# Hybrid network of windowed attention, gated linear attention, convolution and MLP

A Trainium2 kernel in Tile, and a series of changes to it. Each change is traced through the code, then its result is given.

The kernel keeps 512 tokens by 1024 features on chip. It splits the operands of the projection matmuls into a rounded high part and a remainder, so that three TensorE products per block recover the precision. Weights stream from HBM in slabs through the `w`, `wh` and `wl` tags, while ScalarE, with VectorE or GpSimd, splits them, and ScalarE and VectorE evict PSUM. Intermediate tiles rotate through the shared tags `t2` (14 slots) and `b8` (13 slots), and PSUM through `acc`, `s`, `tp`, `o` and `m`. The helper `weave` interleaves the projection matmuls with the attention and gated-attention generators. Between conflicting accesses of a tile, Tile adds semaphore waits unless an earlier wait already covers them, except between two TensorE instructions, which get queue order only, and a tile's slot is released once every instruction that accesses it has finished.

## The inputs

The reference program's inputs, by name, type and shape:

~~~text
x: float32 [1, 512, 1024]
norm_mix_pre: float32 [1, 1024]
w_in: float32 [1, 1024, 2336]
w_gate_up_fwd: float32 [1, 16, 256]
b_gate_fwd: float32 [1, 256]
w_gate_up_bwd: float32 [1, 16, 256]
b_gate_bwd: float32 [1, 256]
gla_norm: float32 [1, 128]
swa_sink: float32 [1, 8]
rel_bias: float32 [32, 8]
w_out: float32 [1, 1024, 1024]
norm_mix_post: float32 [1, 1024]
norm_mlp_pre: float32 [1, 1024]
w_up: float32 [1, 1024, 4096]
w_down: float32 [1, 4096, 1024]
norm_mlp_post: float32 [1, 1024]
pre_norm_2: float32 [2, 1024]
post_norm_2: float32 [2, 1024]
a_w_in_2: float32 [1, 1024, 2304]
a_sinks_2: float32 [1, 8]
b_pool_w_2: float32 [1, 4, 128, 128]
b_pool_scale_2: float32 [1, 512]
ab_w_out_2: float32 [1, 1024, 1024]
c_w_in_2: float32 [1, 1024, 3072]
c_dw_w_2: float32 [1, 31, 1, 1024]
c_dw_b_2: float32 [1, 1024]
c_ln_g_2: float32 [1, 1024]
c_ln_b_2: float32 [1, 1024]
c_w_out_2: float32 [1, 1024, 1024]
~~~

## The kernel

This version passes the check below. Parts that the changes do not touch are left out, as marked.

~~~python
from contextlib import ExitStack, contextmanager, nullcontext
import concourse.bass as bass
import concourse.tile as tile
from concourse import mybir
from concourse._compat import with_exitstack
F32 = mybir.dt.float32
F32R = mybir.dt.float32r
U32 = mybir.dt.uint32
AF = mybir.ActivationFunctionType
ALU = mybir.AluOpType
AX = mybir.AxisListType
PSUM = bass.MemoryType.PSUM
DRAM = bass.MemoryType.DRAM
T = 512
D = 1024
EPS = 1e-6
PARTS = ((0, 256), (256, 256))
PE_BLOCK, N_PE = 7, 16
LN_STEPS = 2
EARLY = 4
FULL, HA, HB = (0, 512), (0, 256), (256, 256)
CONV_AFTER = {0: ((0, *FULL, 31),), 1: ((1, *FULL, 0),), 2: ((2, *FULL, 6),), 3: ((3, *FULL, 0),), 4: ((4, *FULL, 31),), 5: ((5, *FULL, 0),), 6: (), 7: ()}
CONV_A = ((6, *HA, 31), (7, *HA, 0))
CONV_B = ((6, *HB, 31), (7, *HB, 0))
DONE = (0,1,2,3,4,5,6,7)
LO = [(0, 0)] * 12
POOL_LO = (1, 3)
LO_MLP = [(0, 0), (1, 1)]
LO_EVEN = [(1, 1), (1, 1)]
TP, PR = 14, 3
PRIO = 1000
PRIO2 = 2500
PRIO0 = 1000
C_IDENT, C_MF, C_MB, C_EDGE, C_SCAN = 0, 128, 256, 384, 448
C_CONST = 960
C_ALIBI = 2048
PSUM_BANKS = {"acc": 2, "s": 2, "tp": 2, "o": 1, "m": 1}
class Net:
    def __init__(self, ctx, tc):
        self.tc, self.nc = tc, tc.nc
        p = lambda name, bufs, **kw: ctx.enter_context(tc.tile_pool(name=name, bufs=bufs, **kw))
        self.const = p("const", 1)
        self.big = p("big", 13)
        self.wp = p("wp", 3)
        self.whp = p("whp", 4)
        self.tp = p("tp", TP)
        self.sqp = p("sqp", 2)
        self.prp = p("prp", PR)
        self.small = p("small", 4)
        self.dram = p("dram", 1, space=DRAM)
        self.psp = {t: p("ps_" + t, n, space=PSUM) for t, n in PSUM_BANKS.items()}
    def b8(self, dt=F32, name="b8"):
        return self.big.tile([128, 4, T], dt, tag="b8", name=name)
    def t2(self, shape=(128, T), dt=F32, name="t2"):
        return self.tp.tile(list(shape), dt, tag="t2", name=name)
    def ps(self, tag, shape=(128, T), name=None):
        return self.psp[tag].tile(list(shape), F32, tag=tag, name=name or "ps_" + tag)
    def xbuf(self):
        return Act([self.b8(F32R, "xh0"), self.b8(F32R, "xh1")], [self.b8(F32R, "xl0"), self.b8(F32R, "xl1")])
    def warm(self, func, after):
        with self.tc.issue_after(after.ins):
            self.nc.scalar.activation(out=self.idle, in_=self.eps, func=func)
    def split_into(self, hi, lo, src):
        nc = self.nc
        nc.scalar.activation(out=hi, in_=src, func=AF.Copy)
        nc.vector.tensor_tensor(out=lo, in0=src, in1=hi.bitcast(F32), op=ALU.subtract)
    def unit(self, loads, width=256, paired=False, dst=None, lo_eng=None, prio=PRIO):
        nc = self.nc
        ctx = self.tc.high_priority(prio) if prio else nullcontext()
        with ctx:
            n = 1024 // width
            raw = self.wp.tile([128, n, width], F32, tag="w", name="w")
            for d, src in loads(raw):
                nc.sync.dma_start(out=d, in_=src)
            if dst is None:
                dst = [(self.whp.tile([128, n, width], F32R, tag="wh", name="wh"),
                        self.whp.tile([128, n, width], F32R, tag="wl", name="wl"))]
            n //= len(dst)
            for d, (hi, lo) in enumerate(dst):
                rw = raw[:, d * n:(d + 1) * n]
                if paired:
                    split = lambda t, f: [t.rearrange(f, v=2, j=2)[:, :, :, i, :] for i in range(2)]
                    rv = split(rw, "p k (v j d) -> p k v j d")
                    hv, lv = (split(t, "p k (j v d) -> p k v j d") for t in (hi, lo))
                else:
                    rv, hv, lv = [rw], [hi], [lo]
                for r, h, l in zip(rv, hv, lv):
                    nc.scalar.activation(out=h, in_=r, func=AF.Copy)
                    (lo_eng or nc.vector).tensor_tensor(out=l, in0=r, in1=h.bitcast(F32), op=ALU.subtract)
        return [(hi[:, k, :], lo[:, k, :]) for hi, lo in dst for k in range(n)]
    def slab(self, *args, **kw):
        return [u for us in self.slab_steps(*args, **kw) for u in us]
    def slab_steps(self, w, c0, r0=0, width=256, rows="n", cols="n", dst=(None, None), lo=(0, 0), prio=PRIO):
        for kh in range(2):
            a = r0 + kh * 512
            def loads(raw, kh=kh, a=a):
                if rows == f"m{kh}":
                    for kv in range(2):
                        yield raw[kv * 64:(kv + 1) * 64], w[
                            a + kv * 256:a + (kv + 1) * 256, c0:c0 + width
                        ].rearrange("(j d) c -> d j c", d=64)
                elif cols == "p":
                    for kv in range(2):
                        yield raw[:, :, kv * 128:(kv + 1) * 128], w[
                            a:a + 512, c0 + kv * 256:c0 + kv * 256 + 128
                        ].rearrange("(k p) c -> p k c", p=128)
                else:
                    yield raw, w[a:a + 512, c0:c0 + width].rearrange("(k p) c -> p k c", p=128)
            yield self.unit(loads, width, cols == "p", dst[kh], self.nc.gpsimd if lo[kh] else None, prio)
    def fm(self, us, i, x, t0=0, nt=T, width=128, tag="acc"):
        nc = self.nc
        ps = self.ps(tag, [width, nt])
        n = 0
        for k, (hi, lo) in enumerate(us):
            xh, xl = x.hi(k, t0, nt), x.lo(k, t0, nt)
            for a, b in ((hi, xh), (hi, xl), (lo, xh)):
                nc.tensor.matmul(out=ps, lhsT=a[:, i * width:(i + 1) * width], rhs=b, start=n == 0, stop=n == 23)
                n += 1
        return ps
    def tm(self, us, x, tb, width=256):
        nc = self.nc
        ps = self.ps("acc", [128, width])
        n = 0
        for k, (hi, lo) in enumerate(us):
            xh, xl = x.hi(k, tb * 128, 128), x.lo(k, tb * 128, 128)
            for a, b in ((xh, hi), (xh, lo), (xl, hi)):
                nc.tensor.matmul(out=ps, lhsT=a, rhs=b, start=n == 0, stop=n == 23)
                n += 1
        return ps
class Act:
    def __init__(self, h, l):
        self.h, self.l = h, l
    def hi(self, k, t0=0, nt=T):
        return self.h[k // 4][:, k % 4, t0:t0 + nt]
    def lo(self, k, t0=0, nt=T):
        return self.l[k // 4][:, k % 4, t0:t0 + nt]
class InOrder:
    def __init__(self, tc):
        self.tc, self.last = tc, {}
    @contextmanager
    def __call__(self):
# ... lines 142 to 144 left out
        for ins in traced[n:]:
            if ins.engine not in (mybir.EngineType.DVE, mybir.EngineType.Activation):
                continue
            if ins.engine in self.last:
                self.tc.add_manual_dep(ins, self.last[ins.engine], mybir.DependencyInfo(
                    mybir.DependencyClass.NoSync, mybir.DependencyReason.DATA), reason="issue order")
            self.last[ins.engine] = ins.name
class Norm:
    def __init__(self, net, eng=None, tag="sq"):
        self.net, self.acc, self.seen = net, net.t2(name="nacc"), set()
        self.eng, self.tag = eng or net.nc.vector, tag
    def add(self, src, t0, nt):
        net, nc = self.net, self.net.nc
        acc = self.acc[:, t0:t0 + nt]
        first = [p for p in PARTS if t0 <= p[0] < t0 + nt and p not in self.seen]
        self.seen.update(first)
        if first:
            nc.scalar.activation(out=acc, in_=src, func=AF.Square)
        else:
            sq = net.sqp.tile([128, nt], F32, tag=self.tag, name="sq")
            nc.scalar.activation(out=sq, in_=src, func=AF.Square)
            self.eng.tensor_tensor(out=acc, in0=acc, in1=sq, op=ALU.add)
    def finish(self, t0, nt):
        st = colsum(self.net, [self.acc[:, t0:t0 + nt]], nt)
        return spread(self.net, rsqrt_cols(self.net, st, nt // 128, 1.0 / D), nt)
def colsum(net, srcs, nt, tag="m"):
    nc = net.nc
    n = nt // 128
    st = net.ps(tag, [128, n], name="st")
    for i in range(n):
        for j, src in enumerate(srcs):
            nc.tensor.matmul(out=st[:, i:i + 1], lhsT=src[:, i * 128:(i + 1) * 128], rhs=net.ones[:, 0:1],
                             start=j == 0, stop=j == len(srcs) - 1)
    return st
def rsqrt_cols(net, src, n, scale, tag="r"):
    nc = net.nc
    r = net.small.tile([128, n], F32, tag=f"{tag}{n}", name="r")
    for i, (d, s) in enumerate([(r[:, i:i + 1], s) for i, s in enumerate(src)] if isinstance(src, list) else [(r, src)]):
        net.last_root = nc.scalar.activation(out=d, in_=s, func=AF.Sqrt, scale=scale, bias=net.eps[:, 0:1])
    nc.vector.reciprocal(out=r, in_=r)
    return r
def spread(net, r, nt, tag="tp"):
    nc = net.nc
    rb = net.ps(tag, [128, nt], name="rb")
    for i in range(nt // 128):
        net.last = nc.tensor.matmul(out=rb[:, i * 128:(i + 1) * 128], lhsT=r[:, i:i + 1].to_broadcast([128, 128]),
                         rhs=net.ident, start=True, stop=True)
    return rb
def attention(net, q, kt, v, bias, sink, nsink, span, done):
    nc = net.nc
    def scores(n, kv):
        kb0, kb1 = max(0, n - 1), min(3, n + 1) if span == 3 else n
        off = (kb0 - (n - 1)) * 128
        w = (kb1 - kb0 + 1) * 128
        r = slice(kv * 64, kv * 64 + 64)
        nm, den, es = (net.small.tile([128, 4], F32, tag=t, name=t) for t in ("nm", "den", "es"))
        ls = []
        for j in range(4):
            s = net.ps("s", [128, w])
            nc.tensor.matmul(out=s, lhsT=q[r, j, n * 128:(n + 1) * 128], rhs=kt[r, kb0 * 128:kb0 * 128 + w],
                             start=True, stop=True)
            l = net.t2([128, w], name="l")
            hd = kv * 4 + j
            nc.vector.tensor_tensor_reduce(out=l, in0=s, in1=bias[kv][:, j, off:off + w], scale=-1.0,
                                           scalar=nsink[:, hd:hd + 1], op0=ALU.add, op1=ALU.min,
                                           accum_out=nm[:, j:j + 1])
            nc.scalar.activation(out=l, in_=l, func=AF.Exp, scale=-1.0, bias=nm[:, j:j + 1],
                                 accum_out=den[:, j:j + 1])
            ls.append(l)
        nc.vector.tensor_tensor(out=es, in0=nm, in1=sink[:, kv * 4:kv * 4 + 4], op=ALU.add)
        nc.scalar.activation(out=es, in_=es, func=AF.Exp)
        return ls, den, es, kb0, w
    def sums(n, kv, o, st):
        ls, den, es, kb0, w = st
        r = slice(kv * 64, kv * 64 + 64)
        nc.vector.tensor_tensor(out=den, in0=den, in1=es, op=ALU.add)
        nc.vector.reciprocal(out=den, in_=den)
        for j in range(4):
            nc.vector.tensor_scalar(out=ls[j], in0=ls[j], scalar1=den[:, j:j + 1], scalar2=None, op0=ALU.mult)
        for i in range(w // 128):
            tps = net.ps("tp", [128, 4, 128])
            for j in range(4):
                nc.tensor.transpose(tps[:, j, :], ls[j][:, i * 128:(i + 1) * 128], net.ident)
            pt = net.t2([128, 4, 128], name="pt")
            if i % 2:
                nc.vector.tensor_copy(out=pt, in_=tps)
            else:
                nc.scalar.activation(out=pt, in_=tps, func=AF.Copy)
            nc.tensor.matmul(out=o[r, :], lhsT=v[:, kb0 + i, r], rhs=pt.rearrange("p j q -> p (j q)"),
                             start=i == 0, stop=i == w // 128 - 1)
    units = [(n, kv) for n in range(4) for kv in range(2)]
    st = scores(*units[0])
    yield
    o = None
    for i, (n, kv) in enumerate(units):
        nxt = scores(*units[i + 1]) if i < 7 else None
        yield
        if kv == 0:
            o = net.ps("o")
        sums(n, kv, o, st)
        if kv == 1:
            done(n, o.rearrange("p (j q) -> p j q", j=4))
        yield
        st = nxt
class Side:
    def __init__(self):
        self.q = []
    def add(self, gen):
        self.q.append(gen)
    def step(self, n=1):
        while n > 0 and self.q:
            try:
                next(self.q[0])
                n -= 1
            except StopIteration:
                self.q.pop(0)
    def drain(self):
        self.step(1 << 30)
def weave(main, side, per):
    due = 0.0
    for step in main:
        step()
        due += per
        while due >= 1.0:
            next(side, None)
            due -= 1.0
    for _ in side:
        pass
@with_exitstack
def net_kernel(ctx: ExitStack, tc: tile.TileContext, a, consts, onehot, out):
    nc = tc.nc
    net = Net(ctx, tc)
    const, small = net.const, net.small
    sync, pool = nc.sync, nc.gpsimd
    al = slice(0, 128)
    cs = const.tile([128, C_CONST], F32, name="cs")
    x_t = [net.b8(name="x_t"), net.b8(name="x_t")]
    x_d = a["x"][0]
    xv = [x_t[tb // 2].rearrange("p a t -> p (a t)")[:, (tb % 2) * D:(tb % 2 + 1) * D] for tb in range(4)]
# ... lines 284 to 288 left out
    rows0 = net.t2([8, 128], name="rows0")
    sync.dma_start(out=cs[:, C_IDENT:C_IDENT + 128], in_=consts[:, C_IDENT:C_IDENT + 128])
    sync.dma_start(out=rows0, in_=names[0][1].rearrange("o (k p) -> (o k) p", p=128))
    w_in = a["w_in"][0]
    for tb in range(2):
        sync.dma_start(out=xv[tb], in_=x_d[tb * 128:(tb + 1) * 128, :])
    net.ident = cs[:, C_IDENT:C_IDENT + 128]
    mask_f = cs[:, C_MF:C_MF + 128].bitcast(U32).unsqueeze(1).to_broadcast([128, 4, 128])
    mask_b = cs[:, C_MB:C_MB + 128].bitcast(U32).unsqueeze(1).to_broadcast([128, 4, 128])
    scan_m = cs[:, C_SCAN:C_SCAN + T]
    edge = cs[:, C_EDGE:C_EDGE + 64].rearrange("p (g t) -> p g t", g=4)
    net.ones = const.tile([128, 2], F32, name="ones")
    nc.vector.memset(net.ones, 1.0)
    net.eps = const.tile([128, 1], F32, name="eps")
    nc.vector.memset(net.eps, EPS)
    net.idle = const.tile([128, 1], F32, name="idle")
    vec = const.tile([128, 96], F32, name="vec")
    col = {nm: i * 8 for i, (nm, _) in enumerate(names)}
    g = lambda nm, k: vec[:, col[nm] + k:col[nm] + k + 1]
    pscale = lambda k: vec[:, 80 + k:81 + k]
    gateb = lambda h: vec[:, 84 + h:85 + h]
    vps = net.ps("m", [128, 8], name="vps0")
    nc.tensor.transpose(vps, rows0, net.ident[0:8, 0:8])
    nc.vector.tensor_copy(out=vec[:, 0:8], in_=vps)
    bias_t = const.tile([128, 8 * 384], F32, name="bias_t")
    ss = const.tile([128, 4], F32, name="ss")
    X = net.xbuf()
    first = InOrder(tc)
    def turn(tbs, tags):
        xp = [net.ps(t, [128, 2, 256], name="xT") for t in tags]
        for i, tb in enumerate(tbs):
            for k in range(8):
                nc.tensor.transpose(xp[k // 2][:, k % 2, i * 128:(i + 1) * 128], xv[tb][:, k * 128:(k + 1) * 128],
                                    net.ident)
        return xp
    def halves(xp, j, t0):
        src, ks = xp[j], (2 * j, 2 * j + 1)
        for i, k in enumerate(ks):
            nc.scalar.activation(out=X.hi(k, t0, 256), in_=src[:, i, :], func=AF.Copy, scale=g("norm_mix_pre", k))
        for i, k in enumerate(ks):
            nc.vector.scalar_tensor_tensor(out=X.lo(k, t0, 256), in0=src[:, i, :], scalar=g("norm_mix_pre", k),
                                           in1=X.hi(k, t0, 256).bitcast(F32), op0=ALU.mult, op1=ALU.subtract)
    def squares(tb):
        nc.scalar.activation(out=bias_t[:, (tb % 3) * D:(tb % 3 + 1) * D], in_=xv[tb], func=AF.Square,
                             accum_out=ss[:, tb:tb + 1])
    with first():
        squares(0)
        squares(1)
    us_kv = net.slab(w_in, 2080, prio=0)
    rel = const.tile([33, 8], F32, name="rel")
    nc.vector.memset(rel, -1e30)
    sync.dma_start(out=rel[0:32, :], in_=a["rel_bias"])
    oh = net.t2([33, 512], name="oh")
    sync.dma_start(out=oh, in_=onehot)
    lps = net.ps("acc", [8, 512], name="lps")
    nc.tensor.matmul(out=lps, lhsT=rel, rhs=oh, start=True, stop=True)
    line = net.t2([8, 512], name="line")
    nc.vector.tensor_copy(out=line, in_=lps)
    line_d = net.dram.tile([8, 512], F32, name="line_d")
    pool.dma_start(out=line_d, in_=line)
    bias = [bias_t[:, kv * 1536:(kv + 1) * 1536].rearrange("p (j s) -> p j s", j=4) for kv in range(2)]
    for tb in range(2, 4):
        sync.dma_start(out=xv[tb], in_=x_d[tb * 128:(tb + 1) * 128, :])
    xp = turn((0, 1), ("tp", "tp", "o", "m"))
    for j in range(4):
        halves(xp, j, 0)
    xp = turn((2, 3), ("acc", "acc", "tp", "tp"))
    kv_ps = [net.fm(us_kv, i, X, 0, 256, tag="s") for i in range(2)]
    for j in range(4):
        halves(xp, j, 256)
    kv_ps += [net.fm(us_kv, i, X, 256, 256, tag=t) for i, t in enumerate(("o", "m"))]
    us_q = []
    for step in net.slab_steps(w_in, 1568, cols="p", prio=0):
        us_q += step
    squares(2)
    squares(3)
    ld = line_d[:]
    for kv in range(2):
        pool.dma_start(out=bias[kv], in_=bass.AP(ld.tensor, ld.offset + kv * 2048, [[1, 128], [512, 4], [1, 384]]))
    r0 = const.tile([128, 4], F32, name="r0")
    nc.scalar.activation(out=r0, in_=ss, func=AF.Sqrt, scale=1.0 / D, bias=net.eps[:, 0:1])
    nc.vector.reciprocal(out=r0, in_=r0)
    rbp = spread(net, r0, T)
    rb = net.t2(name="rb0")
    nc.scalar.activation(out=rb, in_=rbp, func=AF.Copy)
    rows = net.t2([88, 128], name="rows")
    for i, (nm, ap) in enumerate(names[1:]):
        pool.dma_start(out=rows[i * 8:(i + 1) * 8, :], in_=ap.rearrange("o (k p) -> (o k) p", p=128))
    pool.dma_start(out=rows[72:76, :], in_=a["b_pool_scale_2"][0:1, :].rearrange("o (k p) -> (o k) p", p=128))
    pool.dma_start(out=rows[76:80, 0:64], in_=a["b_gate_fwd"][0:1, :].rearrange("o (h p) -> (o h) p", p=64))
    pool.dma_start(out=rows[76:80, 64:128], in_=a["b_gate_bwd"][0:1, :].rearrange("o (h p) -> (o h) p", p=64))
    vps = net.ps("tp", [128, 80], name="vps")
    nc.tensor.transpose(vps, rows[0:80, :], net.ident[0:80, 0:80])
    nc.vector.tensor_copy(out=vec[:, 8:88], in_=vps)
    def sinks(ap, nm):
        s = const.tile([128, 8], F32, name=nm)
        pool.dma_start(out=s, in_=ap.to_broadcast([128, 8]))
        ns = const.tile([128, 8], F32, name=nm + "n")
        nc.vector.tensor_scalar(out=ns, in0=s, scalar1=-1.0, scalar2=None, op0=ALU.mult)
        return s, ns
    sink1, nsink1 = sinks(a["swa_sink"][0:1, :], "sk1")
    gnorm = const.tile([128, 128], F32, name="gnorm")
    pool.dma_start(out=gnorm, in_=a["gla_norm"][0:1, :].to_broadcast([128, 128]))
    taps = const.tile([128, 8, 32], F32, name="taps")
    wg = net.t2([32, 4, 128], name="wg")
    pool.memset(wg, 0.0)
    pool.dma_start(out=wg[0:16, :, 0:64], in_=a["w_gate_up_fwd"][0].rearrange("r (h d) -> r h d", h=4))
    last = pool.dma_start(out=wg[16:32, :, 64:128], in_=a["w_gate_up_bwd"][0].rearrange("r (h d) -> r h d", h=4))
    with tc.issue_after(last.ins):
        pool.dma_start(out=cs[:, 128:C_CONST], in_=consts[:, 128:C_CONST])
    def scaled(dst, ps, t0=0, nt=T, scale=None, mul=None):
        m = (mul if mul is not None else rb)[:, t0:t0 + nt]
        if scale is None:
            nc.vector.tensor_tensor(out=dst, in0=ps, in1=m, op=ALU.mult)
        else:
            nc.vector.scalar_tensor_tensor(out=dst, in0=ps, scalar=scale, in1=m, op0=ALU.mult, op1=ALU.mult)
    def v_tok(vt):
        vps = net.ps("tp", [128, 4, 128], name="vps")
        for tb in range(4):
            nc.tensor.transpose(vps[:, tb, :], vt[:, tb * 128:(tb + 1) * 128], net.ident)
        v = net.t2([128, 4, 128], name="vs")
        nc.scalar.activation(out=v, in_=vps, func=AF.Copy)
        return v
    kt, vt = net.t2(name="kt"), net.t2(name="vt")
    for i, ps in enumerate(kv_ps):
        t0 = i // 2 * 256
        scaled((kt, vt)[i % 2][:, t0:t0 + 256], ps, t0, 256)
    q = net.b8(name="q_s")
    back = lambda t: t.rearrange("p (n c) -> p n c", c=128)
    for sl in range(2):
        us = us_q if sl == 0 else net.slab(w_in, 1568 + 128, cols="p")
        for j in range(2):
            ps = net.fm(us, j, X)
            nc.vector.scalar_tensor_tensor(out=back(q[:, sl * 2 + j, :])[:, :, ::-1], in0=back(ps), scalar=0.125,
                                           in1=back(rb), op0=ALU.mult, op1=ALU.mult)
    v = v_tok(vt)
    M = net.xbuf()
    def done1(n, o):
        tt = slice(n * 128, n * 128 + 128)
        o = o[:, :, ::-1]
        nc.scalar.activation(out=M.h[1][:, :, tt], in_=o, func=AF.Copy)
        nc.vector.tensor_tensor(out=M.l[1][:, :, tt], in0=o, in1=M.h[1][:, :, tt].bitcast(F32), op=ALU.subtract)
    q_g, k_g, b_g = net.b8(name="q_g"), net.b8(name="k_g"), net.b8(name="b_g")
    dec = const.tile([128, 4, 8], F32, name="dec")
    def gates():
        with tc.high_priority(PRIO):
            zraw = net.wp.tile([128, 8, 32], F32, tag="w", name="zraw")
            sync.dma_start(out=zraw, in_=w_in[:, 1536:1568].rearrange("(k p) c -> p k c", p=128))
            zh = net.whp.tile([128, 8, 32], F32R, tag="wh", name="zh")
            zl = net.whp.tile([128, 8, 32], F32R, tag="wl", name="zl")
            net.split_into(zh, zl, zraw)
        zu = [(zh[:, k, :], zl[:, k, :]) for k in range(8)]
        z = net.t2([32, T], name="z")
        nc.vector.tensor_tensor(out=z, in0=net.fm(zu, 0, X, width=32), in1=rb[0:32, :], op=ALU.mult)
        es = []
        for h in range(4):
            gp = net.ps(("tp", "tp", "m", "o")[h], name="gp")
            nc.tensor.matmul(out=gp, lhsT=wg[:, h, :], rhs=z, start=True, stop=True)
            e = net.t2(name="e")
            nc.scalar.activation(out=e, in_=gp, func=AF.Abs, bias=gateb(h))
            nc.vector.tensor_scalar(out=b_g[:, h, :], in0=gp, scalar1=gateb(h), scalar2=0.0, op0=ALU.add, op1=ALU.min)
            es.append(e)
        for e in es:
            nc.scalar.activation(out=e, in_=e, func=AF.Exp, scale=-1.0)
        for e in es:
            nc.scalar.activation(out=e, in_=e, func=AF.Ln, bias=1.0)
        for h in range(4):
            b = b_g[:, h, :]
            nc.vector.tensor_tensor(out=es[h], in0=b, in1=es[h], op=ALU.subtract)
            for rr, st_ in ((slice(0, 64), 1), (slice(64, 128), -1)):
                nc.vector.tensor_tensor_scan(out=b[rr, ::st_], data0=scan_m[rr], data1=es[h][rr, ::st_], initial=0.0,
                                             op0=ALU.mult, op1=ALU.add)
    def qk(c0, dst, scale):
        us = []
        def block(j):
            if not us:
                us.extend(net.slab(w_in, c0))
            ps = net.fm(us, j, X)
            t = net.t2(name="qk")
            scaled(t, ps, scale=scale)
            for i in range(2):
                for o in range(2):
                    nc.scalar.activation(out=dst[o * 64:o * 64 + 64, 2 * j + i, :], in_=t[i * 64:i * 64 + 64, :],
                                         func=AF.Copy)
        return [lambda j=j: block(j) for j in range(2)]
    main = [gates] + qk(256, k_g, None) + qk(0, q_g, 0.125)
    weave(main, attention(net, q, kt, v, bias, sink1, nsink1, 3, done1), 3.4)
    va = net.b8(name="va")
    ga = net.b8(name="ga")
    o_g = net.b8(name="o_g")
    oss = const.tile([128, 16], F32, name="oss")
    am = [net.t2([128, 4, 128], name=f"am{d}") for d in range(2)]
    Sh = [net.t2([128, 4, 128], name=f"S{i}") for i in range(2)]
    S = lambda rr, c: Sh[c // 4][rr, c % 4, :]
    for t in am + Sh:
        pool.memset(t, 0.0)
    chunks = lambda t: t.rearrange("p (c t) -> p c t", c=8)
    def gla():
        hs = {}
        def decays(h):
            b = b_g[:, h, :]
            b3 = chunks(b)
            d_ = dec[:, h, :]
            nc.scalar.activation(out=d_[0:64, :], in_=b3[0:64, :, 63], func=AF.Exp, scale=1.0 / 16)
            nc.scalar.activation(out=d_[64:128, :], in_=b3[64:128, :, 0], func=AF.Exp, scale=1.0 / 16)
            ki, qd, ks = net.t2(name="ki"), net.t2(name="qd"), net.t2(name="ks")
            nc.scalar.activation(out=ki, in_=b, func=AF.Exp, scale=-1.0 / 16)
            nc.scalar.activation(out=qd, in_=b, func=AF.Exp, scale=1.0 / 16)
            nc.vector.tensor_tensor(out=ki, in0=ki, in1=k_g[:, h, :], op=ALU.mult)
            nc.vector.tensor_tensor(out=ks.rearrange("p (c t) -> p c t", c=8), in0=chunks(ki),
                                    in1=d_.unsqueeze(2).to_broadcast([128, 8, 64]), op=ALU.mult)
            nc.vector.tensor_tensor(out=qd, in0=qd, in1=q_g[:, h, :], op=ALU.mult)
            kps = net.ps("tp", [128, 4, 128], name="kps")
            for tb in range(4):
                nc.tensor.transpose(kps[:, tb, :], ks[:, tb * 128:(tb + 1) * 128], net.ident)
            kst = net.t2([128, 4, 128], name="kst")
            nc.scalar.activation(out=kst, in_=kps, func=AF.Copy)
            hs[h] = ki, qd, kst
        def states(h):
# ... lines 508 to 510 left out
            for hf in range(2):
                dp = net.ps("s", [128, 4, 128], name="dp")
                for i in range(4):
                    c = i * 2 + hf
                    rr = slice((c % 2) * 64, (c % 2) * 64 + 64)
                    nc.tensor.matmul(out=dp[:, i, :], lhsT=kst[rr, c // 2, :], rhs=va[rr, c // 2, h * 128:(h + 1) * 128],
                                     start=True, stop=True)
                ds.append(dp)
            for step in range(7):
                for lo_, c, d in ((0, step, 1), (64, 7 - step, -1)):
                    rr = slice(lo_, lo_ + 64)
                    src = ds[c % 2][rr, c // 2, :]
                    if step == 0:
                        nc.scalar.activation(out=S(rr, c + d), in_=src, func=AF.Copy)
                    else:
                        nc.vector.scalar_tensor_tensor(out=S(rr, c + d), in0=S(rr, c), scalar=d_[rr, c:c + 1],
                                                       in1=src, op0=ALU.mult, op1=ALU.add)
            for d, mask in enumerate((mask_f, mask_b)):
                rr = slice(d * 64, d * 64 + 64)
                ap_ = net.ps("tp", [128, 4, 128], name="ap")
                for tb in range(4):
                    tt = slice(tb * 128, tb * 128 + 128)
                    nc.tensor.matmul(out=ap_[:, tb, :], lhsT=ki[rr, tt], rhs=qd[rr, tt], start=True, stop=True)
                nc.vector.copy_predicated(out=am[d], mask=mask, data=ap_)
        def outs(h):
            ki, qd, kst = hs.pop(h)
            vh = lambda tb: va[:, tb, h * 128:(h + 1) * 128]
            op_ = net.ps("o", [128, 4, 128], name="op")
            for tb in range(4):
                nc.tensor.matmul(out=op_[:, tb, :], lhsT=am[0][:, tb, :], rhs=vh(tb), start=True, stop=False)
                nc.tensor.matmul(out=op_[:, tb, :], lhsT=am[1][:, tb, :], rhs=vh(tb), start=False, stop=False)
                for i in range(2):
                    c = tb * 2 + i
                    nc.tensor.matmul(out=op_[i * 64:i * 64 + 64, tb, :], lhsT=qd[:, c * 64:c * 64 + 64], rhs=S(al, c),
                                     start=False, stop=True)
            sq = net.t2([128, 4, 128], name="sqo")
            nc.scalar.activation(out=sq, in_=op_, func=AF.Square)
            nc.scalar.activation(out=o_g[:, h, :], in_=op_.rearrange("p a b -> p (a b)"), func=AF.Copy)
            nc.vector.tensor_reduce(out=oss[:, h * 4:h * 4 + 4], in_=sq, axis=AX.X, op=ALU.add)
        decays(0)
# ... lines 551 to 559 left out
    def tok(c0, dst, eng):
        us = []
        def block(tb):
            if not us:
                us.extend(net.slab(w_in, c0))
            ps = net.tm(us, X, tb)
            nc.scalar.activation(out=dst(tb), in_=ps, func=AF.Copy, scale=r0[:, tb:tb + 1])
        return [lambda tb=tb: block(tb) for tb in range(4)]
    cols = lambda t, i: lambda tb: t[:, tb, i * 256:(i + 1) * 256]
    gla_side = gla()
    for step in tok(512, cols(va, 0), 0):
        step()
    weave(tok(768, cols(va, 1), 0) + tok(1024, cols(ga, 0), 0) + tok(1280, cols(ga, 1), 0), gla_side, 1.1)
    for tb in range(4):
        gt = ga[:, tb, :]
        nc.scalar.activation(out=gt, in_=gt, func=AF.Silu)
        gv = gt.rearrange("p (h d) -> p h d", h=4)
        pool.tensor_tensor(out=gv, in0=gv, in1=gnorm.unsqueeze(1).to_broadcast([128, 4, 128]), op=ALU.mult)
    ro = rsqrt_cols(net, oss, 16, 1.0 / 128)
    for h in range(4):
        tp = net.ps("tp", name="otp")
        for tb in range(4):
            ov = o_g[:, h, tb * 128:(tb + 1) * 128]
            nc.vector.scalar_tensor_tensor(out=ov, in0=ov, scalar=ro[:, h * 4 + tb:h * 4 + tb + 1],
                                           in1=ga[:, tb, h * 128:(h + 1) * 128], op0=ALU.mult, op1=ALU.mult)
            nc.tensor.transpose(tp[:, tb * 128:(tb + 1) * 128], ov, net.ident)
        net.split_into(M.hi(h), M.lo(h), tp)
    H = [net.b8(name="h"), net.b8(name="h")]
    class Post:
        def __init__(self, gpost, gpre, scaled=False, folded=True):
            self.gpost, self.gpre, self.scaled, self.folded = gpost, gpre, scaled, folded
            self.order = InOrder(tc)
            self.y = [net.b8(name="y"), net.b8(name="y")]
            self.norm = self.X = self.rb = None
        def yb(self, k, t0, nt):
            return self.y[k // 4][:, k % 4, t0:t0 + nt]
        def sq(self, src, t0, nt):
            if self.norm is None:
                self.norm = Norm(net)
            self.norm.add(src, t0, nt)
        def take(self, k, ps, t0, nt):
            nc.scalar.activation(out=self.yb(k, t0, nt), in_=ps, func=AF.Copy, scale=g(self.gpost, k))
            self.sq(ps, t0, nt)
        def finish(self, t0, nt):
            if self.X is None:
                self.X = net.xbuf()
                if not self.scaled:
                    self.rb = net.t2(name="rbs")
            X, order = self.X, self.order
            pair = lambda t, j: t[j // 2][:, (j % 2) * 2:(j % 2) * 2 + 2, t0:t0 + nt]
            acc = net.t2([128, 2, nt], name="nacc2")
            rb = self.norm.finish(t0, nt)
# ... lines 612 to 620 left out
            def add_h(j, eng):
                eng.tensor_tensor(out=pair(H, j), in0=pair(self.y, j), in1=pair(H, j), op=ALU.add)
            def hi(j):
                for k in (j * 2, j * 2 + 1):
                    nc.scalar.activation(out=X.hi(k, t0, nt), in_=H[k // 4][:, k % 4, t0:t0 + nt], func=AF.Copy,
                                         scale=g(self.gpre, k))
            def lo(j):
                for k in (j * 2, j * 2 + 1):
                    nc.vector.scalar_tensor_tensor(out=X.lo(k, t0, nt), in0=H[k // 4][:, k % 4, t0:t0 + nt],
                                                   scalar=g(self.gpre, k), in1=X.hi(k, t0, nt).bitcast(F32),
                                                   op0=ALU.mult, op1=ALU.subtract)
            sqs = []
            sts = [net.ps(t, [128, 1], name="st") for t in ("s", "s")] if self.scaled else None
            def square(j):
                d = acc if not sqs else net.prp.tile([128, 2, nt], F32, tag="pr", name="sn")
                nc.scalar.activation(out=d, in_=pair(H, j), func=AF.Square)
                sqs.append(d)
            def gather(i):
                nc.vector.tensor_tensor(out=acc, in0=acc, in1=sqs[i], op=ALU.add)
# ... lines 640 to 710 left out
    A, B = PARTS
    LATE = [(k, None) for k in range(4)] + [(k, p) for p in PARTS for k in range(4, 8)]
    BOTH = [(k, p) for h in range(2) for p in PARTS for k in range(h * 4, h * 4 + 4)]
    def blocks(slab_of, order, x, sink, split, per=3):
        us = {}
        def get(s):
            if s not in us:
                us[s] = slab_of(s)
            return us[s]
# ... lines 720 to 726 left out
    def residual():
        for k in range(8):
            xk = net.t2([128, 4, 128], name="xk")
            sync.dma_start(out=xk, in_=x_d[:, k * 128:(k + 1) * 128].rearrange("(b p) c -> p b c", p=128))
            ps = net.ps("s", name="xT2")
            for tb in range(4):
                nc.tensor.transpose(ps[:, tb * 128:(tb + 1) * 128], xk[:, tb, :], net.ident)
            nc.scalar.activation(out=H[k // 4][:, k % 4, :], in_=ps, func=AF.Copy)
            yield
# ... lines 736 to 742 left out
    for gi in range(4):
        F = net.xbuf()
        def relu2(k, ps, t0, nt):
            v_ = net.t2([128, nt], name="v_")
            nc.vector.scalar_tensor_tensor(out=v_, in0=ps, scalar=0.0, in1=rb[:, t0:t0 + nt], op0=ALU.max, op1=ALU.mult)
            nc.scalar.activation(out=F.hi(k, t0, nt), in_=v_, func=AF.Square)
            pool.tensor_tensor(out=v_, in0=v_, in1=v_, op=ALU.mult)
            nc.vector.tensor_tensor(out=F.lo(k, t0, nt), in0=v_, in1=F.hi(k, t0, nt).bitcast(F32), op=ALU.subtract)
# ... lines 751 to 764 left out
            def take(k, ps, t0, nt):
                y = post.yb(k, t0, nt)
                nc.vector.tensor_tensor(out=y, in0=y, in1=ps, op=ALU.add)
                post.sq(y, t0, nt)
# ... lines 769 to 787 left out
    def put_a(tag, ps, t0, nt):
        if tag[0] == "g":
            sg = sga[:, tag[1], t0:t0 + nt]
            scaled(sg, ps, t0, nt)
            nc.scalar.activation(out=sg, in_=sg, func=AF.Silu)
        elif tag[0] == "q":
            scaled(q[:, tag[1], t0:t0 + nt], ps, t0, nt, scale=0.125)
        else:
            scaled({"k": kt, "v": vt}[tag[0]][:, t0:t0 + nt], ps, t0, nt)
    def slab_a(s):
        return net.slab(wa, (768, 896, 512, 0, 128)[s], cols="n" if s == 2 else "p", lo=LO_EVEN[s] if s < 2 else (0, 0))
# ... lines 799 to 803 left out
    M = net.xbuf()
    def done2(n, o):
        tt = slice(n * 128, n * 128 + 128)
        y = net.t2([128, 4, 128], name="ya")
        nc.vector.tensor_tensor(out=y, in0=o, in1=sga[:, :, tt], op=ALU.mult)
        nc.scalar.activation(out=M.h[0][:, :, tt], in_=y, func=AF.Copy)
        nc.vector.tensor_tensor(out=M.l[0][:, :, tt], in0=y, in1=M.h[0][:, :, tt].bitcast(F32), op=ALU.subtract)
# ... lines 811 to 825 left out
    def gb_block(us, gq):
        if not us:
            us.extend(net.slab(wa, 1792 + (gq // 2) * 256))
        scaled(sgb[:, gq, :], net.fm(us, gq % 2, X))
# ... lines 830 to 850 left out
    X = post.X
    wc = a["c_w_in_2"][0]
    mean_w = const.tile([128, 128], F32, name="mean_w")
    nc.vector.memset(mean_w, 1.0 / D)
    mhalf = const.tile([128, 2], F32, name="mhalf")
# ... lines 856 to 859 left out
    def tap_range(k, t0, nt):
        lo_of = lambda s: max(s - t0, 0)
        src = lambda s: blk(gl, k)[:, t0 + lo_of(s) - s:t0 + nt - s]
        return lambda s: taps[:, k, 30 - s:31 - s], lo_of, src
    def conv_pe(k):
        _, z, src = tap_range(k, 0, T)
        cp = net.ps("o", name="cp")
        for s in range(N_PE):
            nc.tensor.matmul(out=cp[:, z(s):T], lhsT=diag[:, s], rhs=src(s), start=s == 0, stop=s == N_PE - 1)
        return cp
    queue = {}
    def note(key, ins):
        queue.setdefault(key, []).append(ins.ins)
        return ins
    def behind(*keys):
        st = ExitStack()
        for key in keys:
            for ins in queue.get(key, [])[-2:]:
                st.enter_context(tc.issue_after(ins))
        return st
    def conv(k, t0, nt, n_pool, cp=None):
# ... lines 881 to 883 left out
        for s in range(n_dve, 31):
# ... lines 885 to 892 left out
            pr = net.prp.tile([128, nt], F32, tag="pr", name="pr")
# ... lines 894 to 897 left out
        def add(s, out):
            return nc.vector.scalar_tensor_tensor(out=out, in0=src(s), scalar=tap(s), in1=cp[:, z(s):nt], op0=ALU.mult,
                                           op1=ALU.add)
# ... lines 901 to 917 left out
    def glu(usa, usb, i, k, parts):
        for t0, nt in parts:
            dst = blk(gl, k)[:, t0:t0 + nt]
            pb = net.fm(usb, i, X, t0, nt)
            pa = net.fm(usa, i, X, t0, nt)
            with tc.high_priority(PRIO):
                nc.scalar.activation(out=dst, in_=pb, func=AF.Sigmoid)
                nc.vector.tensor_tensor(out=dst, in0=pa, in1=dst, op=ALU.mult)
            side.step(5)
# ... lines 927 to 953 left out
    def wide(hf, u):
        if not hf:
            dst = None
        elif u < 2:
            dst = [(w8[:, u * 2 + d:u * 2 + d + 1], w2()) for d in range(2)]
        else:
            dst = [(w2(), w2()) for d in range(2)]
        ws[hf] += net.unit(lambda raw: [(raw, wl[u * 256:u * 256 + 256, hf * T:hf * T + T].rearrange(
            "(k p) c -> p k c", p=128))], T, dst=dst, prio=0)
# ... lines 963 to 968 left out
    Y = net.xbuf()
    def layer_norm(t0, nt):
# ... lines 971 to 978 left out
        for j in range(4):
# ... lines 980 to 982 left out
            sq = net.sqp.tile([128, 2, nt], F32, tag="sq", name="sn")
# ... lines 984 to 989 left out
        r = small.tile([128, nt // 128], F32, tag="rln", name="rln")
# ... lines 991 to 1006 left out
    ssq = const.tile([128, 4, 2], F32, name="ssq")
    def products(ps, tb, hf, k):
        xh, xl = Y.hi(k, tb * 128, 128), Y.lo(k, tb * 128, 128)
        hi, lo = ws[hf][k]
        for n, (a_, b_) in enumerate(((xh, hi), (xh, lo), (xl, hi))):
            nc.tensor.matmul(out=ps, lhsT=a_, rhs=b_, start=k == 0 and n == 0, stop=k == 7 and n == 2)
    def evict(ps, tb, hf):
        nc.vector.tensor_tensor(out=zt(tb)[:, hf * T:(hf + 1) * T], in0=ps, in1=gpost[:, hf * T:(hf + 1) * T], op=ALU.mult)
        sq = net.sqp.tile([128, T], F32, tag="sq", name="sq")
        nc.scalar.activation(out=sq, in_=ps, func=AF.Square, accum_out=ssq[:, tb, hf:hf + 1])
    def residual_out(tb):
        st = small.tile([128, 1], F32, tag="st1", name="st1")
# ... lines 1019 to 1058 left out
_INS = [
# ... lines 1060 to 1093 left out
def kernel(**inputs):
# ... lines 1095 to 1101 left out
    def put(name, arr):
        arr = _np.ascontiguousarray(arr)
        arrays[f"in_{name}_dram"] = arr
        return nc.dram_tensor(f"in_{name}_dram", arr.shape, _mybir.dt.from_np(arr.dtype), kind="ExternalInput").ap()
# ... lines 1106 to 1109 left out
    out = nc.dram_tensor("out_0_dram", (1, T, D), _mybir.dt.float32, kind="ExternalOutput").ap()
# ... lines 1111 to 1115 left out
~~~

## The check

Each version is built for the chip and then run in the instruction-level simulator with its race detector on. The run must end, and the outputs must be finite and agree with the reference within bounds. A version can fail by a data race (a PSUM bank conflict among them), a semaphore race, a deadlock, NaN or inf, wrong values, a read of memory that it has not written, or a refusal by the build. The simulator fills memory that was never written with NaN and refuses most reads of bytes that still belong to an earlier tile. Tile gives a tile its slot at its first write; tiles of one tag take their slots in the order in which the code first writes them, while other ready work may be reordered; a deadlock over slots is found when the kernel is built.

## Change 1, to the kernel above

~~~diff
--- before.py
+++ after.py
@@ -357,6 +357,24 @@
     for j in range(4):
         halves(xp, j, 256)
     kv_ps += [net.fm(us_kv, i, X, 256, 256, tag=t) for i, t in enumerate(("o", "m"))]
+    wg = net.t2([32, 4, 128], name="wg")
+    rowg = net.t2([8, 128], name="rowg")
+    pool.memset(wg, 0.0)
+    pool.dma_start(out=rowg[0:4, :], in_=a["b_pool_scale_2"][0:1, :].rearrange("o (k p) -> (o k) p", p=128))
+    for i, nm in enumerate(("fwd", "bwd")):
+        pool.dma_start(out=rowg[4:8, i * 64:i * 64 + 64], in_=a["b_gate_" + nm][0:1, :].rearrange("o (h p) -> (o h) p", p=64))
+        pool.dma_start(out=wg[i * 16:i * 16 + 16, :, i * 64:i * 64 + 64],
+                       in_=a["w_gate_up_" + nm][0].rearrange("r (h d) -> r h d", h=4))
+    pool.dma_start(out=cs[:, 128:C_CONST], in_=consts[:, 128:C_CONST])
+    vps = net.ps("acc", [128, 8], name="vpsg")
+    nc.tensor.transpose(vps, rowg, net.ident[0:8, 0:8])
+    nc.vector.tensor_copy(out=vec[:, 80:88], in_=vps)
+    with nullcontext():
+        zraw = net.wp.tile([128, 8, 32], F32, tag="w", name="zraw")
+        sync.dma_start(out=zraw, in_=w_in[:, 1536:1568].rearrange("(k p) c -> p k c", p=128))
+        zh = net.whp.tile([128, 8, 32], F32R, tag="wh", name="zh")
+        zl = net.whp.tile([128, 8, 32], F32R, tag="wl", name="zl")
+        net.split_into(zh, zl, zraw)
     us_q = []
     for step in net.slab_steps(w_in, 1568, cols="p", prio=0):
         us_q += step
~~~

The change adds, ahead of the `us_q` loads, loads of `wg`, `rowg`, `cs` and `zraw`, a transpose into `vec[:, 80:88]` and a split into `zh` and `zl`, keeping the later copies. Two things are to be checked: whether both writes of `cs[:, 128:C_CONST]` and `vec[:, 80:88]` are ordered with their readers, and whether `zh` and `zl` leave `wh` and `wl` slots for `us_q`.

Both DMAs into `cs[:, 128:C_CONST]` copy the same `consts` columns. The new copy fills `vec[:, 80:88]` from `rowg`; the later one, `vec[:, 8:88]`, takes those columns from `rows[72:80]`, loaded from the same inputs. The three DMAs into `rowg` cover all eight rows, so the transpose reads only written bytes. The Trainium skill's page "DMA: Bandwidth & Descriptors" says that a shared queue does not order two DMAs; here the tracked overlap does, with a completion wait. The printed readers, such as `gateb(h)` and `scan_m`, come after both writes in the code and wait for the second. Both places are ordered.

Tags `wh` and `wl` have four slots each, claimed by two `us_kv` units, the new pair, then two `us_q` units. `gates` binds its own `zh` and `zl`, so only `split_into` accesses the new pair, which is released after the subtraction. The `us_kv` units are released by the `kv_ps` matmuls, printed earlier and independent of `us_q`. The fifth claim therefore finds a slot.

Verdict: it passes the check.

Result: the version passed the check.

## Change 2, on top of change 1

~~~diff
--- before.py
+++ after.py
@@ -29,6 +29,7 @@
 LO_EVEN = [(1, 1), (1, 1)]
 TP, PR = 14, 3
 PRIO = 1000
+WV1 = 4.2
 PRIO2 = 2500
 PRIO0 = 1000
 C_IDENT, C_MF, C_MB, C_EDGE, C_SCAN = 0, 128, 256, 384, 448
@@ -389,15 +390,12 @@
     rbp = spread(net, r0, T)
     rb = net.t2(name="rb0")
     nc.scalar.activation(out=rb, in_=rbp, func=AF.Copy)
-    rows = net.t2([88, 128], name="rows")
+    rows = net.t2([72, 128], name="rows")
     for i, (nm, ap) in enumerate(names[1:]):
         pool.dma_start(out=rows[i * 8:(i + 1) * 8, :], in_=ap.rearrange("o (k p) -> (o k) p", p=128))
-    pool.dma_start(out=rows[72:76, :], in_=a["b_pool_scale_2"][0:1, :].rearrange("o (k p) -> (o k) p", p=128))
-    pool.dma_start(out=rows[76:80, 0:64], in_=a["b_gate_fwd"][0:1, :].rearrange("o (h p) -> (o h) p", p=64))
-    pool.dma_start(out=rows[76:80, 64:128], in_=a["b_gate_bwd"][0:1, :].rearrange("o (h p) -> (o h) p", p=64))
-    vps = net.ps("tp", [128, 80], name="vps")
-    nc.tensor.transpose(vps, rows[0:80, :], net.ident[0:80, 0:80])
-    nc.vector.tensor_copy(out=vec[:, 8:88], in_=vps)
+    vps = net.ps("tp", [128, 72], name="vps")
+    nc.tensor.transpose(vps, rows, net.ident[0:72, 0:72])
+    nc.vector.tensor_copy(out=vec[:, 8:80], in_=vps)
     def sinks(ap, nm):
         s = const.tile([128, 8], F32, name=nm)
         pool.dma_start(out=s, in_=ap.to_broadcast([128, 8]))
@@ -408,12 +406,6 @@
     gnorm = const.tile([128, 128], F32, name="gnorm")
     pool.dma_start(out=gnorm, in_=a["gla_norm"][0:1, :].to_broadcast([128, 128]))
     taps = const.tile([128, 8, 32], F32, name="taps")
-    wg = net.t2([32, 4, 128], name="wg")
-    pool.memset(wg, 0.0)
-    pool.dma_start(out=wg[0:16, :, 0:64], in_=a["w_gate_up_fwd"][0].rearrange("r (h d) -> r h d", h=4))
-    last = pool.dma_start(out=wg[16:32, :, 64:128], in_=a["w_gate_up_bwd"][0].rearrange("r (h d) -> r h d", h=4))
-    with tc.issue_after(last.ins):
-        pool.dma_start(out=cs[:, 128:C_CONST], in_=consts[:, 128:C_CONST])
     def scaled(dst, ps, t0=0, nt=T, scale=None, mul=None):
         m = (mul if mul is not None else rb)[:, t0:t0 + nt]
         if scale is None:
@@ -427,34 +419,9 @@
         v = net.t2([128, 4, 128], name="vs")
         nc.scalar.activation(out=v, in_=vps, func=AF.Copy)
         return v
-    kt, vt = net.t2(name="kt"), net.t2(name="vt")
-    for i, ps in enumerate(kv_ps):
-        t0 = i // 2 * 256
-        scaled((kt, vt)[i % 2][:, t0:t0 + 256], ps, t0, 256)
-    q = net.b8(name="q_s")
-    back = lambda t: t.rearrange("p (n c) -> p n c", c=128)
-    for sl in range(2):
-        us = us_q if sl == 0 else net.slab(w_in, 1568 + 128, cols="p")
-        for j in range(2):
-            ps = net.fm(us, j, X)
-            nc.vector.scalar_tensor_tensor(out=back(q[:, sl * 2 + j, :])[:, :, ::-1], in0=back(ps), scalar=0.125,
-                                           in1=back(rb), op0=ALU.mult, op1=ALU.mult)
-    v = v_tok(vt)
-    M = net.xbuf()
-    def done1(n, o):
-        tt = slice(n * 128, n * 128 + 128)
-        o = o[:, :, ::-1]
-        nc.scalar.activation(out=M.h[1][:, :, tt], in_=o, func=AF.Copy)
-        nc.vector.tensor_tensor(out=M.l[1][:, :, tt], in0=o, in1=M.h[1][:, :, tt].bitcast(F32), op=ALU.subtract)
     q_g, k_g, b_g = net.b8(name="q_g"), net.b8(name="k_g"), net.b8(name="b_g")
     dec = const.tile([128, 4, 8], F32, name="dec")
     def gates():
-        with tc.high_priority(PRIO):
-            zraw = net.wp.tile([128, 8, 32], F32, tag="w", name="zraw")
-            sync.dma_start(out=zraw, in_=w_in[:, 1536:1568].rearrange("(k p) c -> p k c", p=128))
-            zh = net.whp.tile([128, 8, 32], F32R, tag="wh", name="zh")
-            zl = net.whp.tile([128, 8, 32], F32R, tag="wl", name="zl")
-            net.split_into(zh, zl, zraw)
         zu = [(zh[:, k, :], zl[:, k, :]) for k in range(8)]
         z = net.t2([32, T], name="z")
         nc.vector.tensor_tensor(out=z, in0=net.fm(zu, 0, X, width=32), in1=rb[0:32, :], op=ALU.mult)
@@ -476,6 +443,26 @@
             for rr, st_ in ((slice(0, 64), 1), (slice(64, 128), -1)):
                 nc.vector.tensor_tensor_scan(out=b[rr, ::st_], data0=scan_m[rr], data1=es[h][rr, ::st_], initial=0.0,
                                              op0=ALU.mult, op1=ALU.add)
+    kt, vt = net.t2(name="kt"), net.t2(name="vt")
+    for i, ps in enumerate(kv_ps):
+        t0 = i // 2 * 256
+        scaled((kt, vt)[i % 2][:, t0:t0 + 256], ps, t0, 256)
+    gates()
+    q = net.b8(name="q_s")
+    back = lambda t: t.rearrange("p (n c) -> p n c", c=128)
+    for sl in range(2):
+        us = us_q if sl == 0 else net.slab(w_in, 1568 + 128, cols="p")
+        for j in range(2):
+            ps = net.fm(us, j, X)
+            nc.vector.scalar_tensor_tensor(out=back(q[:, sl * 2 + j, :])[:, :, ::-1], in0=back(ps), scalar=0.125,
+                                           in1=back(rb), op0=ALU.mult, op1=ALU.mult)
+    v = v_tok(vt)
+    M = net.xbuf()
+    def done1(n, o):
+        tt = slice(n * 128, n * 128 + 128)
+        o = o[:, :, ::-1]
+        nc.scalar.activation(out=M.h[1][:, :, tt], in_=o, func=AF.Copy)
+        nc.vector.tensor_tensor(out=M.l[1][:, :, tt], in0=o, in1=M.h[1][:, :, tt].bitcast(F32), op=ALU.subtract)
     def qk(c0, dst, scale):
         us = []
         def block(j):
@@ -489,8 +476,8 @@
                     nc.scalar.activation(out=dst[o * 64:o * 64 + 64, 2 * j + i, :], in_=t[i * 64:i * 64 + 64, :],
                                          func=AF.Copy)
         return [lambda j=j: block(j) for j in range(2)]
-    main = [gates] + qk(256, k_g, None) + qk(0, q_g, 0.125)
-    weave(main, attention(net, q, kt, v, bias, sink1, nsink1, 3, done1), 3.4)
+    main = qk(256, k_g, None) + qk(0, q_g, 0.125)
+    weave(main, attention(net, q, kt, v, bias, sink1, nsink1, 3, done1), WV1)
     va = net.b8(name="va")
     ga = net.b8(name="ga")
     o_g = net.b8(name="o_g")
~~~

The change drops the later loads of `wg`, `cs` and `zraw`, shortens `rows` to 72, calls `gates()` between the `kt`/`vt` evictions and `q`, and weaves at `WV1`. Two things are to be checked: whether `kv_ps` is fully read before `gates()` needs the `o` and `m` slots, and whether `zh` and `zl` can stay live past the `us_q` loads within the `wh` and `wl` slots.

`kv_ps` holds two tiles of tag `s`, then one of `o` and one of `m`. Their only reader is the `scaled` loop into `kt` and `vt`, which needs `rb` and two `t2` slots. `gates()` now follows that loop, so in `t2` the order is `rows0`, `oh`, `line`, `wg`, `rowg`, `rb0`, `rows`, `kt`, `vt`, `z` and four `e`: 14 claims on 14 slots. No eviction depends on anything in `gates`. The loop therefore empties `o` and `m`, and `gp` for `h` of 2 and 3 takes them.

Tag `wh`, like `wl`, has four slots, claimed by two `us_kv` units, `zh`, two `us_q` units, then two units of the slab at `1568 + 128`. The `kv_ps` matmuls free the `us_kv` pair, so `zh` and `us_q` occupy three slots and the slab's first unit the fourth. Its second unit waits for `net.fm(zu, 0, X, width=32)` or the `us_q` matmuls. Those come earlier in the code and need only `X`, loaded weights and `acc` banks with earlier evictions, so a slot comes free.

Verdict: it passes the check.

Result: the version passed the check.

## Change 3, to the kernel above

~~~diff
--- before.py
+++ after.py
@@ -458,6 +458,26 @@
             for rr, st_ in ((slice(0, 64), 1), (slice(64, 128), -1)):
                 nc.vector.tensor_tensor_scan(out=b[rr, ::st_], data0=scan_m[rr], data1=es[h][rr, ::st_], initial=0.0,
                                              op0=ALU.mult, op1=ALU.add)
+    gates()
+    kt, vt = net.t2(name="kt"), net.t2(name="vt")
+    for i, ps in enumerate(kv_ps):
+        t0 = i // 2 * 256
+        scaled((kt, vt)[i % 2][:, t0:t0 + 256], ps, t0, 256)
+    q = net.b8(name="q_s")
+    back = lambda t: t.rearrange("p (n c) -> p n c", c=128)
+    for sl in range(2):
+        us = us_q if sl == 0 else net.slab(w_in, 1568 + 128, cols="p")
+        for j in range(2):
+            ps = net.fm(us, j, X)
+            nc.vector.scalar_tensor_tensor(out=back(q[:, sl * 2 + j, :])[:, :, ::-1], in0=back(ps), scalar=0.125,
+                                           in1=back(rb), op0=ALU.mult, op1=ALU.mult)
+    v = v_tok(vt)
+    M = net.xbuf()
+    def done1(n, o):
+        tt = slice(n * 128, n * 128 + 128)
+        o = o[:, :, ::-1]
+        nc.scalar.activation(out=M.h[1][:, :, tt], in_=o, func=AF.Copy)
+        nc.vector.tensor_tensor(out=M.l[1][:, :, tt], in0=o, in1=M.h[1][:, :, tt].bitcast(F32), op=ALU.subtract)
     def qk(c0, dst, scale):
         us = []
         def block(j):
~~~

The change inserts a `gates()` call after its definition, then a second copy of the `kt`, `vt`, `q`, `v`, `M` and `done1` code, keeping the first copy and `gates` in `main`. Two things are to be checked: whether `us_q` can stay live to its second use within the `wh` and `wl` slots, and whether the second reads of `kv_ps` can finish before `gp` needs the `o` and `m` slots.

Claims on `wh` run: two `us_kv` units, two `us_q` units, two for the first slab at `1568 + 128`, `zh`, then two for the second slab. `us_q` keeps two of the four slots. The first slab's pair is freed by its own matmuls, and `zh` takes one. The second reading of `us_q` is written before the second slab, into a new `b8` tile, so its slots come free in turn. That place holds.

The tile `kv_ps[3]` sits in the only `m` bank and `kv_ps[2]` in the only `o` bank. The second `scaled` loop reads both again, so the first loop does not release them. The inserted `gates()` stands between the loops, and its `gp` for `h` of 2 needs `m`.

That bank waits for the second `vt` eviction. The second `kt` and `vt` follow the four `e` tiles in the first-write order of `t2`. The third `e` is first written by `AF.Abs` from that same `gp`. The circle is closed; `h` of 3 meets it through `o`.

Verdict: it deadlocks.

Result: the version deadlocked.

~~~text
DeadlockException: Deadlock detected!
Tile gp_565 (needed by I-566, InstMatmult from kernel.py::446) is waiting for a slot of tag 'm' of pool 'ps_m' (bufs=1); all of that tag's slots are held by ps_m_293.
Tile gp_570 (needed by I-571, InstMatmult from kernel.py::446) is waiting for a slot of tag 'o' of pool 'ps_o' (bufs=1); all of that tag's slots are held by ps_o_268.
Tile wh_1390 (needed by I-1392, InstActivation from kernel.py::88) is waiting for a slot of tag 'wh' (without tag= or offset=, a tile's tag is its name) of pool 'whp' (bufs=4); all of that tag's slots are held by wh_1144, wh_1150, wh_883, wh_889.
Tile w_1510 (needed by I-1511, InstDMACopy from kernel.py::74) is waiting for a slot of tag 'w' (without tag= or offset=, a tile's tag is its name) of pool 'wp' (bufs=3); all of that tag's slots are held by w_1388, w_1394, w_1504.
[cut]
~~~

## Change 4, on top of change 2

~~~diff
--- before.py
+++ after.py
@@ -422,6 +422,12 @@
     q_g, k_g, b_g = net.b8(name="q_g"), net.b8(name="k_g"), net.b8(name="b_g")
     dec = const.tile([128, 4, 8], F32, name="dec")
     def gates():
+        with tc.high_priority(PRIO):
+            zraw = net.wp.tile([128, 8, 32], F32, tag="w", name="zraw")
+            sync.dma_start(out=zraw, in_=w_in[:, 1536:1568].rearrange("(k p) c -> p k c", p=128))
+            zh = net.whp.tile([128, 8, 32], F32R, tag="wh", name="zh")
+            zl = net.whp.tile([128, 8, 32], F32R, tag="wl", name="zl")
+            net.split_into(zh, zl, zraw)
         zu = [(zh[:, k, :], zl[:, k, :]) for k in range(8)]
         z = net.t2([32, T], name="z")
         nc.vector.tensor_tensor(out=z, in0=net.fm(zu, 0, X, width=32), in1=rb[0:32, :], op=ALU.mult)
~~~

The change makes `gates()` load `zraw` and split it into its own `zh` and `zl` at high priority, while the earlier load and split remain. Two things are to be checked: whether the new `zraw`, `zh` and `zl` get slots of `w`, `wh` and `wl` beside `us_q`, and whether the earlier `zh` and `zl`, with no matmul reading them, still release theirs.

The raw tag `w` has three slots, claimed by two `us_kv` tiles, the early `zraw`, two `us_q` tiles, then the new `zraw`. Each is freed by its own split. In `wh` and `wl`, with four slots each, the order is two `us_kv` units, the early pair, two `us_q` units, the new pair, then the slab at `1568 + 128`. High priority does not change that order. The `kv_ps` matmuls free `us_kv`, so when `us_q` holds two slots, the new `zh` and `zl` have room. The slab's second unit can wait for the `zu` or `us_q` matmuls, which precede it in the code and do not depend on it.

Inside `gates`, `zh` and `zl` are now local names, and `zu` is built from them. The early pair's only accesses are in `split_into`: ScalarE writes `zh`, then VectorE reads it and writes `zl`. Release needs only a tile's recorded accesses, not a matmul. Once that subtraction is done, both early tiles give up their slots, one of each tag.

Verdict: it passes the check.

Result: the version passed the check.

## Change 5, on top of change 2

~~~diff
--- before.py
+++ after.py
@@ -443,6 +443,7 @@
             for rr, st_ in ((slice(0, 64), 1), (slice(64, 128), -1)):
                 nc.vector.tensor_tensor_scan(out=b[rr, ::st_], data0=scan_m[rr], data1=es[h][rr, ::st_], initial=0.0,
                                              op0=ALU.mult, op1=ALU.add)
+    gates()
     kt, vt = net.t2(name="kt"), net.t2(name="vt")
     for i, ps in enumerate(kv_ps):
         t0 = i // 2 * 256
~~~

The change adds a `gates()` call ahead of the `kt` and `vt` evictions, keeping the existing call after them. Two things are to be checked: whether `kv_ps` can be read into `kt` and `vt` before `gp` needs the `o` and `m` slots, given the first-write order of tag `t2`, and whether `wg`, `zh` and `zl` stay valid through the second call.

`kv_ps[2]` occupies the single `o` bank and `kv_ps[3]` the single `m` bank; both are released only by the `scaled` loop into `kt` and `vt`. The added `gates()` stands before that loop. Its `gp` tiles use `tp`, `tp`, `m`, `o`, so the first two proceed and the one for `h` of 2 waits for `m`.

Releasing `m` needs the second `vt` eviction. In tag `t2` the first writes now run `z`, four `e`, `kt`, `vt`. Twelve claims precede `kt`, so 14 slots suffice; order is what blocks. `kt` and `vt` cannot start until the third `e` is written, and `AF.Abs` writes it from the `gp` that is waiting for `m`. The circle closes, and `h` of 3 waits for `o` through `kt` likewise.

`wg`, `zh` and `zl` have readers in both calls, so they stay live through the second. In `wh`, `zh` and the two `us_q` units take three of four slots, so this place holds. The schedule still stops inside the first call.

Verdict: it deadlocks.

Result: the version deadlocked.

~~~text
DeadlockException: Deadlock detected!
Tile gp_429 (needed by I-430, InstMatmult from kernel.py::431) is waiting for a slot of tag 'm' of pool 'ps_m' (bufs=1); all of that tag's slots are held by ps_m_293.
Tile gp_434 (needed by I-435, InstMatmult from kernel.py::431) is waiting for a slot of tag 'o' of pool 'ps_o' (bufs=1); all of that tag's slots are held by ps_o_268.
Tile wh_1248 (needed by I-1250, InstActivation from kernel.py::89) is waiting for a slot of tag 'wh' (without tag= or offset=, a tile's tag is its name) of pool 'whp' (bufs=4); all of that tag's slots are held by wh_668, wh_674, wh_945, wh_951.
Tile w_1368 (needed by I-1369, InstDMACopy from kernel.py::75) is waiting for a slot of tag 'w' (without tag= or offset=, a tile's tag is its name) of pool 'wp' (bufs=3); all of that tag's slots are held by w_1246, w_1252, w_1362.
[cut]
~~~

## Change 6, to the kernel above

~~~diff
--- before.py
+++ after.py
@@ -371,15 +371,12 @@
     rbp = spread(net, r0, T)
     rb = net.t2(name="rb0")
     nc.scalar.activation(out=rb, in_=rbp, func=AF.Copy)
-    rows = net.t2([88, 128], name="rows")
+    rows = net.t2([72, 128], name="rows")
     for i, (nm, ap) in enumerate(names[1:]):
         pool.dma_start(out=rows[i * 8:(i + 1) * 8, :], in_=ap.rearrange("o (k p) -> (o k) p", p=128))
-    pool.dma_start(out=rows[72:76, :], in_=a["b_pool_scale_2"][0:1, :].rearrange("o (k p) -> (o k) p", p=128))
-    pool.dma_start(out=rows[76:80, 0:64], in_=a["b_gate_fwd"][0:1, :].rearrange("o (h p) -> (o h) p", p=64))
-    pool.dma_start(out=rows[76:80, 64:128], in_=a["b_gate_bwd"][0:1, :].rearrange("o (h p) -> (o h) p", p=64))
-    vps = net.ps("tp", [128, 80], name="vps")
-    nc.tensor.transpose(vps, rows[0:80, :], net.ident[0:80, 0:80])
-    nc.vector.tensor_copy(out=vec[:, 8:88], in_=vps)
+    vps = net.ps("tp", [128, 72], name="vps")
+    nc.tensor.transpose(vps, rows, net.ident[0:72, 0:72])
+    nc.vector.tensor_copy(out=vec[:, 8:80], in_=vps)
     def sinks(ap, nm):
         s = const.tile([128, 8], F32, name=nm)
         pool.dma_start(out=s, in_=ap.to_broadcast([128, 8]))
~~~

The change shortens `rows` to 72 partitions, removes the loads of `b_pool_scale_2`, `b_gate_fwd` and `b_gate_bwd`, and narrows the transpose and copy to `vec[:, 8:80]`. Two things are to be checked: whether the loads from `names[1:]` fill all 72 partitions of `rows`, and whether the columns of `vec` that `pscale` and `gateb` select are written before they are read.

The loop over `names[1:]` writes `rows[i * 8:(i + 1) * 8, :]`, eight partitions per name. `col` gives each name eight columns of `vec`, and `pscale` starts at column 80, so there are ten names and nine in the loop. Nine times eight is 72, so `rows` is full, and the transpose with `net.ident[0:72, 0:72]` reads only loaded data. That place holds.

`vec` is a `const` tile of 96 columns with no memset. The copy of `vps0` writes `vec[:, 0:8]`, and the narrowed copy writes `vec[:, 8:80]`. Partitions 72 to 79 of the old `rows` were the source for columns 80 to 87, and both those loads and that part of the copy are gone. `gateb(h)` selects `vec[:, 84 + h:85 + h]`, columns 84 to 87.

`gates` is the first step of `main`. There `AF.Abs` takes `bias=gateb(h)` and the `tensor_scalar` takes `scalar1=gateb(h)`, with no earlier write to those columns. Columns 80 to 83, for `pscale`, are left unwritten too. The gates read memory in `vec` that nothing has filled.

Verdict: it reads memory that it has not written, or goes out of bounds.

Result: the version read memory that it had not written, or went out of bounds.

~~~text
RuntimeError: Attempt to read data for sbuf tensor vec_109 (id: 13) accessed memory that's uninitialized
~~~
